# A change to a kernel

A Trainium2 kernel in raw Bass. Each change is traced through the code before it is run; then its result is given, and at the end why.

## The inputs

From the reference program:

~~~python
D_MODEL = 1024
BATCH = 1
SEQ = 256
DEPTH = 2
GRID_W = 64
CTX_LEN = 256
HEAD_DIM = 64
N_SLOTS = D_MODEL // HEAD_DIM
CONV_CH = D_MODEL // 2
CONV_W = 3
NA_HEADS = N_SLOTS // 2
NA_ROWS = 8
NA_COLS = 16
SWA_HEADS = N_SLOTS // 2
SWA_KV_HEADS = max(1, SWA_HEADS // 4)
SWA_WINDOW = 128
BLOCK = 128
DIFF_HEADS = N_SLOTS // 4
D_FF = 256 * math.ceil(8 * D_MODEL / 3 / 256)
N_EXPERTS = 8
TOP_K = 2
D_FF_EXPERT = D_FF // 2
ROPE_THETA = 10000.0
EPS = 1e-6
NEG = -1e30
N_EVEN = (DEPTH + 1) // 2
N_ODD = DEPTH // 2
NA_W = NA_HEADS * HEAD_DIM
EV_Q = 3 * CONV_CH + NA_W
EV_KV = 2 * NA_W
EV_OUT = CONV_CH + NA_W
C_Q = SWA_HEADS * HEAD_DIM
C_KV = SWA_KV_HEADS * HEAD_DIM
D_QK = DIFF_HEADS * 2 * HEAD_DIM
D_V = DIFF_HEADS * 2 * HEAD_DIM
OD_Q = C_Q + D_QK
OD_KV = 2 * C_KV + D_QK + D_V
OD_OUT = C_Q + D_V
NORM_EPS = 1e-6
D_FF_2 = 2816
CONV_CH_2 = 1024
CONV_WIDTH = 31
SSM_D_INNER = 1024
SSM_HEAD_DIM = 64
SSM_HEADS = SSM_D_INNER // SSM_HEAD_DIM
SSM_GROUPS = 2
def setup_inputs(seed=0):
    out = dict(first_inputs(seed))
    for name, value in second_inputs(seed + 1).items():
        if name != "x":
            out[name + "_2"] = value
    return out
def setup_inputs(seed=0):
    import zlib
    import numpy as np
    out = dict(_drawn_inputs(seed))
    spreads = {}
    factors = {'ev_q_g': 8.0,
     'ev_k_g': 8.0,
     'ev_rpb': 8.0,
     'od_cq_g': 8.0,
     'od_ck_g': 8.0,
     'od_sink': 8.0,
     'od_dq_g': 6.592,
     'od_dk_g': 3.808,
     'od_lam_q1': 2.892,
     'od_lam_k2': 4.086,
     'od_subln_g': 3.364,
     'conv_dw_b_2': 2.708,
     'conv_ln_b_2': 5.211,
     'ssm_conv_b_2': 3.173}
    for name, (base, spread) in spreads.items():
        noise = np.random.default_rng([zlib.crc32(name.encode()), seed]).standard_normal(out[name].shape)
        drawn = base * np.exp(spread * noise) if base else spread * noise
        out[name] = jnp.asarray(drawn.astype(out[name].dtype))
    for name, factor in factors.items():
        out[name] = (out[name] * factor).astype(out[name].dtype)
    return out
~~~

## The kernel

This version passes the check below. Parts that the changes do not touch are left out, as marked.

~~~python
from contextlib import ExitStack
import concourse.bass as bass
from concourse import mybir
import numpy as np
F32 = mybir.dt.float32
F32R = mybir.dt.float32r
ACT = mybir.ActivationFunctionType
ALU = mybir.AluOpType
AX = mybir.AxisListType
P = 128
TOK = 256
NT = TOK // P
D = 1024
KD = D // P
N = 512
HD = 64
RAWS = 4
EPS = 1e-6
LAM_INIT = 0.8 - 0.6 * float(np.exp(-0.3))
FF = 2816
# ... lines 21 to 29 left out
        self.turn = None
        self.per = 0
    def at(self, ahead=0):
# ... lines 33 to 51 left out
        self.eng, self.sem, self.plan, self.key, self.n = eng, sem, plan, key, 0
    def put(self, ins, name=None):
        ins.then_inc(self.sem, 1)
        self.n += 1
        for each in name if isinstance(name, tuple) else (name,):
            if each:
                self.plan["new"][each] = (self.key, self.n)
        return ins
    def link(self, ins, name=None):
        self.put(ins, name)
        self.eng.wait_ge(self.sem, self.n)
def constants():
    i = np.arange(P)
    ident = np.eye(P)
    upto = (i[:, None] <= i[None, :]) * 1.0
    after = (i[:, None] > i[None, :]) * 1.0
# ... lines 68 to 73 left out
    before = np.broadcast_to((e[None, :] < e[:, None]).reshape(1, -1) * 1.0, (P, EXPERTS * EXPERTS))
    iota = np.broadcast_to(np.arange(TOK + 1) * 1.0, (P, TOK + 1))
    base = np.concatenate([ident, upto, after, lat, ctx, before, pick, iota], 1)
# ... lines 77 to 79 left out
    c0 = np.clip(col - 8, 0, 64 - 16)
    near = np.where((kcol >= c0[..., None]) & (kcol < c0[..., None] + 16), 0.0, -1e30)
    band = np.where(np.abs(key - tok[..., None]) <= 128, 0.0, -1e30)
# ... lines 83 to 85 left out
    cos, sin = np.cos(ang), np.sin(ang)
# ... lines 87 to 97 left out
def program(nc, a, out, plan):
# ... lines 99 to 102 left out
    def sem(name):
        if name not in sems:
            sems[name] = ctx.enter_context(nc.semaphore(name))
        return sems[name]
    def sb(name, shape, dt=F32):
        return ctx.enter_context(nc.sbuf_tensor(name, shape, dt))
    h = sb("h", [P, NT, D])
    hc = sb("hc", [P, NT, D])
# ... lines 111 to 116 left out
    tmp = sb("tmp", [P, NT, D])
# ... lines 118 to 122 left out
    ident, upto, after = kb[:, 0:P], kb[:, P:2 * P], kb[:, 2 * P:3 * P]
    pick_lat, pick_ctx = kb[:, 3 * P:4 * P], kb[:, 4 * P:5 * P]
    before = kb[:, 5 * P:5 * P + 64]
# ... lines 126 to 132 left out
    ss = sb("ss", [P, 96])
    negm = sb("negm", [P, 64])
    den = sb("den", [P, 64])
    mhalf = sb("mhalf", [P, 96])
    few = sb("few", [P, 16])
    seed, epsc, onec, sublng, lame = few[:, 0:2], few[:, 2:3], few[:, 3:4], few[:, 4:5], few[:, 5:9]
# ... lines 139 to 161 left out
    R_E = region("e", p=([P, 2, NT, 6 * N], F32), qT=([P, 4, 2 * TOK], F32), kT=([P, 4, 2 * TOK], F32),
# ... lines 163 to 185 left out
    psum = [ctx.enter_context(nc.psum_tensor(f"bank{i}", [P, N], F32)) for i in range(8)]
    G, U, O, T = psum[0:2], psum[2:4], psum[4:6], psum[6:8]
# ... lines 188 to 222 left out
        def after(self, name):
            if not plan["dry"]:
                key, n = old[name]
                self.eng.wait_ge(sem(f"{key}_done"), n)
        def columns(self, w, k, c0, n):
            for k0 in range(0, k // P, 4):
                self.unit(tiles(w, k0, 4, c0, n), 4, n)
# ... lines 230 to 260 left out
        def step(self, between=None):
            ahead = self.until is None or self.r.n < self.until
            if ahead:
                self.half(0)
            self.used.n += 1
            if between:
                self.eng.wait_ge(sem("w_used"), twice(self.used, 0))
                between()
            if ahead:
                self.half(1)
                self.r.n += 1
            if self.beside:
                self.beside(self.steps)
                self.steps += 1
# ... lines 275 to 292 left out
        def tile_by_tile(self, xh, xl, k0, kt, n, banks, start, stop, mark=False):
# ... lines 294 to 376 left out
        units = [tiles(w, k, 4, j * N, n) for j, n in enumerate(widths(FF)) for w in (w1, w3) for k in (0, 4)]
        units += [tiles(w2, k0, kt, c * N, N) for c in range(2) for k0, kt in down_spans(FF, c)]
        g = 0
        for at, src in enumerate(units):
# ... lines 381 to 554 left out
    class Engine:
        def __init__(self, eng, key):
            self.eng, self.key = eng, key
            self.chain = Chain(eng, sem(f"{key}_done"), plan, key)
            self.put, self.link = self.chain.put, self.chain.link
            self.outs = Count()
        def after(self, *names):
            for name in names:
                if plan["dry"]:
                    continue
# ... lines 565 to 579 stand in the diff
            done = 0
            for xh, xl, k in xs:
# ... lines 582 to 588 left out
            e.outs.n += 1
# ... lines 590 to 597 stand in the diff
                    post(c // N, banks)
                    e.eng.sem_inc(sem("out_done"), 1)
# ... lines 600 to 602 left out
                for t in range(NT):
                    ins = nc.scalar.activation(to(t, c, n), banks[t][:, 0:n], ACT.Copy,
                                               scale=scale(t) if scale else 1.0)
                ins.then_inc(sem("out_done"), 1)
            for u in range(k // P // 4):
                if post and c + N >= cols_ and u == k // P // 4 - 1:
                    s.last(lambda done: post(1, banks, done))
                    e.eng.sem_inc(sem("out_done"), 1)
                    continue
                s.step(take if u == k // P // 4 - 1 else None)
            e.outs.n += 1
# ... lines 614 to 620 stand in the diff
                    s.last(lambda done: post(1, banks, done))
# ... lines 622 to 633 left out
    def root_pool(e, tag, c0, c1, width, dep):
        e.after(dep)
        s_ = ss[:, c0:c1]
        e.link(nc.gpsimd.tensor_scalar(s_, s_, 1.0 / width, EPS, ALU.mult, ALU.add))
        e.link(nc.gpsimd.tensor_tensor(s_, s_, mhalf[:, c0:c1], ALU.pow), tag + ":root")
# ... lines 639 to 644 left out
    xf = y[:, :, :].rearrange("p t d -> p (t d)").rearrange("p (k c) -> p k c", k=KD)
# ... lines 646 to 650 left out
        pairs = [G, U, O]
# ... lines 652 to 673 left out
    def norm_dve(e, src, tag, to=None):
# ... lines 675 to 698 left out
        taken = {None: (), "ffn": (1,), "proj": ((e.outs.n - 1) % 3,)}[posted]
        first = e.outs.n % 3 if tag[:3] == "in_" else 0
# ... lines 701 to 704 left out
        def turn(t, half):
            e.after(f"{of}:h{t}{half}")
            for k in range(4):
                ins = nc.tensor.transpose(banks[t][half][:, k * P:k * P + P],
                                          h[:, t, (4 * half + k) * P:(4 * half + k) * P + P], ident)
            e.put(ins, f"{tag}:xT{t}{half}")
# ... lines 711 to 716 left out
        s.needs[(0, 0)] = lambda: e.after(f"{tag}:x00")
        s.needs[(1, 0)] = second_tile
        s.needs[(0, 4)] = lambda: e.after(f"{tag}:x01")
        s.needs[(1, 4)] = lambda: e.after(f"{tag}:x11")
# ... lines 721 to 764 left out
    def follow(e, s, tag, pairs=4):
# ... lines 766 to 793 left out
        for n, (row, to) in enumerate(vec_sums(p)):
# ... lines 795 to 802 left out
        p, row = (st, 3 + st)[group // 2], group % 2
# ... lines 804 to 810 left out
        at = 0
# ... lines 812 to 843 left out
        part = 2 + 3 * g
# ... lines 845 to 861 left out
        e.eng.wait_ge(sem("out_done"), outs + c + 1)
# ... lines 863 to 870 left out
    def resid_dve(e, hh, tag, outs=None, banks=GATES):
        e.after(tag + ":gate")
        if outs is not None:
            e.eng.wait_ge(sem("out_done"), outs)
# ... lines 875 to 895 left out
        for tile, row, src in prm_src:
# ... lines 897 to 943 left out
        for g, part in enumerate((2, 5)):
# ... lines 945 to 947 left out
            e.eng.wait_ge(sem("out_done"), e.outs.n - 2)
        bank = (G, U, O)[e.outs.n % 3][0]
        for k0 in (0, 4):
# ... lines 951 to 967 left out
                e.eng.wait_ge(sem("out_done"), 2)
# ... lines 969 to 974 left out
        e.eng.wait_ge(sem("out_done"), 4)
# ... lines 976 to 979 left out
            e.eng.wait_ge(sem("out_done"), e.outs.n - 1)
# ... lines 981 to 984 left out
        bank = (G, U, O)[e.outs.n % 3][0]
        part, c0 = c // 2, c * N % D
        to = {0: mr[0:4, c0:c0 + N], 1: mr[0:4, D + c0:D + c0 + N], 2: gates[0:4, 0, c0:c0 + N],
              3: late_rows[0:4, c0:c0 + N], 4: late_rows[0:4, D + c0:D + c0 + N],
              5: gates[0:4, 1, c0:c0 + N]}[part]
        def take():
            nc.scalar.activation(to, bank[0:4, :], ACT.Copy).then_inc(sem("out_done"), 1)
# ... lines 992 to 1004 left out
        scale, shift = modulated(0, 0, 0)
# ... lines 1006 to 1014 left out
    def mod_columns_dve(e, i, gain, cols_, name, bank=None):
# ... lines 1016 to 1042 left out
    def cut_pair(e, name, b, of=None):
        of = xf if of is None else of
# ... lines 1045 to 1048 left out
    class Early:
# ... lines 1050 to 1069 left out
        def cut_dve(self, e, s, r):
            e.after(f"{self.tag}:xe{r}")
            e.eng.wait_ge(sem("w_used"), twice(s.used, 0))
# ... lines 1073 to 1077 left out
    def cut_x(e, name, pairs, dep):
        for b in pairs:
            e.after(dep(b))
            cut_pair(e, name, b)
    prob = [tmp[:, i, 0:N] for i in range(2)]
# ... lines 1083 to 1089 stand in the diff
            it = items[i]
            if ready:
                ready(e, i)
            if i >= 2:
                e.eng.wait_ge(sem("exp_done"), base + i - 1)
            bank = SC[i % 2]
            n = it["n"]
            adds = it["adds"]
# ... lines 1098 to 1101 left out
        def outputs(i):
            it = items[i]
            e.eng.wait_ge(sem("probT_done"), base + i + 1)
# ... lines 1105 to 1110 left out
            ins.then_inc(sem("out_ready"), 1)
        scores(0)
        for i in range(last):
            if i + 1 < last:
                scores(i + 1)
# ... lines 1116 to 1126 stand in the diff
        def take(i):
            e.eng.wait_ge(sem("prob_turned"), base + i + 1)
            if i >= 2:
                e.eng.wait_ge(sem("out_ready"), base + i - 1)
            n = items[i]["n"]
            nc.vector.tensor_copy(probT[i % 2][:, 0:n], PT[i % 2][:, 0:n]).then_inc(sem("probT_done"), 1)
# ... lines 1133 to 1139 stand in the diff
                nc.vector.tensor_reduce(col, SC[i % 2][:, 0:it["n"]], AX.X, ALU.max, negate=True)\
                    .then_inc(sem("max_done"), 1)
            if i >= 1:
                take(i - 1)
            if every:
                every(i)
        take(len(items) - 1)
    def attn_act(e, base, items, also=None):
        for i, it in enumerate(items):
            if also:
                also(i)
            e.eng.wait_ge(sem("max_done"), base + i + 1)
            if i >= 2:
                e.eng.wait_ge(sem("prob_turned"), base + i - 1)
            nc.scalar.activation(prob[i % 2][:, 0:it["n"]], SC[i % 2][:, 0:it["n"]], ACT.Exp,
                                 bias=negm[:, i:i + 1], accum_out=den[:, i:i + 1]).then_inc(sem("exp_done"), 1)
    def paired(ap, half):
        return ap.rearrange("p (j s d) -> p j s d", s=2, d=HD)[:, :, half, :]
    def over(col_ap, heads, width):
        return col_ap.rearrange("p (h o) -> p h o", o=1).broadcast_to([P, heads, width])
# ... lines 1160 to 1167 left out
        items = []
        for hd in range(NA_H):
# ... lines 1170 to 1179 left out
    EV_ORDER = [c * N for c in (3, 4, 0, 1, 2, 5)]
# ... lines 1181 to 1193 left out
        for hd in range(NA_H):
# ... lines 1195 to 1216 left out
        both = p_e[:, st, t, 1536:2560].rearrange("p (a h d) -> p a h d", a=2, d=HD)
# ... lines 1218 to 1237 left out
                e.eng.wait_ge(sem("out_done"), outs)
# ... lines 1239 to 1263 left out
                e.eng.wait_ge(sem("out_done"), outs + 3)
# ... lines 1265 to 1269 left out
            e.eng.wait_ge(sem("out_done"), outs + 3)
# ... lines 1271 to 1304 left out
            e.eng.wait_ge(sem("out_done"), e.outs.n - 1)
            e.put(turn_pairs((G, U, O)[(e.outs.n + 1) % 3], rows_(1), 1536), "qT_ps1")
    halves = lambda ap: ap.rearrange("p (k t) -> p k t", k=2)
# ... lines 1308 to 1333 left out
    def conv_tile_dve(e, st, b, to=None, gate=None):
        to = xf if to is None else to
# ... lines 1336 to 1353 left out
    def heads_out_dve(e, tag, n_items, base, head_at):
        e.eng.wait_ge(sem("out_ready"), base + n_items)
        e.eng.wait_ge(sem("exp_done"), base + n_items)
        e.link(nc.vector.reciprocal(den[:, 0:n_items], den[:, 0:n_items]))
        for t in range(NT):
            for half in range(2):
                r = den[:, 0:n_items].rearrange("p (h t) -> p h t", t=NT)[:, head_at(half), t:t + 1]
                e.link(nc.vector.tensor_tensor(
                    tmp[:, t, 0:N].rearrange("p (h d) -> p h d", d=HD)[:, head_at(half), :],
                    paired(psum[4 + 2 * half + t][:, :], half), r.broadcast_to([P, 4, HD]), ALU.mult), tag + ":o")
    def heads_out_pe(e, tag, rows_=lambda t: tmp[:, t, :]):
        e.after(tag + ":o")
        for b in range(4):
            for t in range(NT):
                c = (b % 2) * TOK + t * P
                ins = nc.tensor.transpose(psum[6 + b // 2][:, c:c + P], rows_(t)[:, b * P:b * P + P], ident)
        e.put(ins, tag + ":oT_ps")
    def heads_out_act(e, tag, first=4, scale=1.0):
        e.after(tag + ":oT_ps")
        for b in range(2):
            e.link(nc.scalar.activation(xf[:, first + 2 * b:first + 2 * b + 2, :].rearrange("p k t -> p (k t)"),
                                        psum[6 + b][:, :], ACT.Identity, scale=scale),
                   (f"{tag}:oT{first // 2 + b}", tag + ":oT"))
    pl, pc, sq, gain, qTo, kTo, band, rope, unit_, gcos, gsin = (
# ... lines 1378 to 1390 stand in the diff
            def take():
                for t in range(NT):
                    ins = nc.scalar.activation(y[:, t, c * N:c * N + N], banks[t][:, :], ACT.Copy)
                ins.then_inc(sem("out_done"), 1)
            s.step(take)
        e.outs.n += 2
    def window_items():
        items = []
        for hd in range(8):
            for t in range(NT):
# ... lines 1401 to 1404 left out
                items.append(dict(n=2 * TOK, q=qTo[half, hd // 2, t * P:t * P + P], k=kTo[half, kv, :],
                                  adds=[(unit_[:, :], band[:, t, :])], v=v, o=psum[4 + 2 * kv + t][:, at:at + P]))
        return items
    def diff_items():
        items = []
        for hd in range(4):
            for i in range(2):
                for t in range(NT):
                    half = slice(i * HD, i * HD + HD)
# ... lines 1414 to 1420 stand in the diff
        side_load(e, kTo[:, 0, :], a["k_band"], "odd")
        side_load(e, rope[:, :, :, :].rearrange("p a t d -> p (a t d)"), a["k_rope"], "odd")
# ... lines 1423 to 1434 left out
        for t in range(NT):
            cos = rope[:, 0, t, :].rearrange("p (o d) -> p o d", o=1)
            sin = rope[:, 1, t, :].rearrange("p (o a b c) -> p o a b c", o=1, a=2, b=2)
# ... lines 1438 to 1443 left out
    by_head = lambda ap: ap.rearrange("p (h d) -> p h d", d=HD)
# ... lines 1445 to 1449 left out
    def odd_products_dve(e, t, parts):
        for hd, n, g in parts:
            part, at = pl[:, t, hd * HD:(hd + n) * HD], hd % 16 * HD
            cos = gcos[:, t, g, :].rearrange("p (o d) -> p o d", o=1).broadcast_to([P, n, HD])
            e.put(nc.vector.tensor_tensor(by_head(cos_part[:, at:at + n * HD]), by_head(part), cos, ALU.mult))
            quad = lambda ap: ap.rearrange("p (h a b c) -> p h a b c", a=2, b=2, c=16)
            sin = gsin[:, t, g, :].rearrange("p (o a b c) -> p o a b c", o=1, a=2, b=2)
            for b in range(2):
                e.put(nc.vector.tensor_tensor(quad(sin_part[:, at:at + n * HD])[:, :, :, b, :],
# ... lines 1459 to 1464 stand in the diff
                                       sin_part[:, at:at + n * HD], ALU.add))
    def odd_scaled_dve(e, src, t, hd, n, c, name):
        part = by_head(src[:, t, hd * HD:(hd + n) * HD])
        e.link(nc.vector.tensor_tensor(part, part, over(ss[:, c:c + n], n, HD), ALU.mult), name)
    def odd_twins_dve(e, src, t, hd, c, to, name):
        twice_ = lambda ap, w: ap.rearrange("p (h o d) -> p h o d", h=2, o=1).broadcast_to([P, 2, 2, w])
# ... lines 1471 to 1477 stand in the diff
            IN_O1.squares_act(e, i - 1)
        if i in (6, 8):
            IN_O1.out_act(e, i // 8)
        if i == 4:
            e.eng.wait_ge(sem("out_done"), outs + 2)
            for t in range(NT):
                e.put(nc.scalar.activation(sq[:, t, 0:OQ], pl[:, t, 0:OQ], ACT.Square), f"sq_q{t}")
    def odd_q_dve(e, s, i, outs):
# ... lines 1486 to 1490 left out
        if i == 4:
            e.after("odd tables")
            e.eng.wait_ge(sem("out_done"), outs + 2)
# ... lines 1494 to 1502 left out
    def odd_k_act(e, i, outs):
        if i == 0:
            e.eng.wait_ge(sem("out_done"), outs)
# ... lines 1506 to 1511 left out
        if i == 4:
            e.eng.wait_ge(sem("out_done"), outs + 2)
# ... lines 1514 to 1516 left out
        if i in (2, 4):
            e.after(f"qoT_ps{i // 4}")
            for b in range(2):
# ... lines 1520 to 1525 stand in the diff
                                       bias=epsc[:, 0:1]), "std_c")
    def odd_k_dve(e, i, outs):
        if i == 0:
            e.after("q_o:root")
            for t in range(NT):
                odd_scaled_dve(e, pl, t, 0, 16, SS_Q + 16 * t, f"q_o{t}")
# ... lines 1532 to 1545 stand in the diff
                odd_scaled_dve(e, pl, t, 20, 8, c + 4, "k_lat")
# ... lines 1547 to 1559 stand in the diff
            for t in range(NT):
                odd_scaled_dve(e, pc, t, 4, 8, SS_C + 12 * t + 4, "k_ctx")
    def odd_q_pe(e, i):
        if i < 2:
            e.after("q_o1" if i == 0 else "qoT0")
            for b in range(4):
                for t in range(NT):
# ... lines 1567 to 1646 stand in the diff
    def wide(i):
# ... lines 1648 to 1673 left out
        at = lambda i: G[0][:, 64 + 8 * i:72 + 8 * i]
# ... lines 1675 to 1762 left out
    def gather_pe(e, i, r, first=None):
# ... lines 1764 to 2023 left out
        part = slice(half * N, half * N + N)
        e.link(nc.vector.scalar_tensor_tensor(out=h[:, t, part], in0=y[:, t, part], scalar=ss[:, t:t + 1],
                                              in1=h[:, t, part], op0=ALU.mult, op1=ALU.add),
               (f"{tag}:h{t}{half}", tag + ":h"))
# ... lines 2028 to 2030 left out
        row = gates[:, i % 2, :]
# ... lines 2032 to 2072 left out
        k, at = (PE_TILES[1], i) if i < 8 else (PE_TILES[0], i - 10)
# ... lines 2074 to 2076 left out
            e.eng.wait_ge(sem("out_done"), outs + 2)
# ... lines 2078 to 2114 left out
        e.eng.wait_ge(sem("out_done"), e.outs.n)
# ... lines 2116 to 2163 left out
            e.eng.wait_ge(sem("out_done"), outs + 3 + half)
# ... lines 2165 to 2192 left out
        for half in range(2):
# ... lines 2194 to 2218 left out
        for _ in taps:
# ... lines 2220 to 2225 left out
        for half in range(2):
# ... lines 2227 to 2250 left out
    heads = lambda ap: ap.rearrange("p (h d) -> p h d", d=HD)
# ... lines 2252 to 2264 left out
        e.link(nc.scalar.activation(ABS, ABS, ACT.Exp, scale=-1.0))
        e.link(nc.scalar.activation(ABS, ABS, ACT.Ln, bias=onec[:, 0:1]))
        e.link(nc.scalar.activation(srow2[:, 1, :], srow2[:, 1, :], ACT.Exp), "a exp")
        e.eng.wait_ge(sem("out_done"), e.outs.n)
# ... lines 2269 to 2363 left out
        e.link(nc.vector.scalar_tensor_tensor(out=DT.rearrange("p t h -> p (t h)"), in0=DT.rearrange("p t h -> p (t h)"),
                                              scalar=0.0, in1=ABS.rearrange("p t h -> p (t h)"),
                                              op0=ALU.max, op1=ALU.add))
# ... lines 2367 to 2436 left out
        items = []
# ... lines 2438 to 2487 left out
            e.eng.wait_ge(sem("out_done"), e.outs.n - 1)
# ... lines 2489 to 2496 left out
        def every(i):
            if i >= 9 and (i - 9) % 8 == 0:
                raw_take((i - 9) // 8)
            for at, part in ((27, merge_low_dve), (30, merge_share_dve)):
                if i == at:
                    part(e, base, 0)
            if i in (31, 32, 34):
                merge_scale_dve(e, 0, (31, 32, 34).index(i))
            if i in (35, 36):
                merge_add_dve(e, 0, i - 34, raw_out(0))
        def raw_take(gi):
            e.eng.wait_ge(sem("out_ready"), base + 8 * gi + 8)
# ... lines 2509 to 2514 left out
        e.eng.wait_ge(sem("exp_done"), base + 24 * (t + 1))
        e.eng.wait_ge(sem("max_done"), base + 24 * (t + 1))
# ... lines 2517 to 2632 left out
    W_ITEMS, D_ITEMS, A_ITEMS = window_items(), diff_items(), dilated_items()
# ... lines 2634 to 2637 left out
    with ctx:
# ... lines 2639 to 2686 left out
        def _(g):
# ... lines 2688 to 2700 left out
            if on(3):
# ... lines 2702 to 2709 stand in the diff
                raw_pool(e, "a0")
# ... lines 2711 to 2726 left out
        def _(act):
# ... lines 2728 to 2755 left out
            if on(3):
                act.sem_inc(sem("out_done"), 2)
                e.outs.n += 2
                for st, (dst, n) in enumerate(((pl, OW), (pc, OW - OQ))):
                    s.with_(lambda i, outs=e.outs.n: (odd_q_act, odd_k_act)[st](e, i, outs))
# ... lines 2761 to 2775 stand in the diff
                router_act(e)
# ... lines 2777 to 2806 left out
        def _(dve):
# ... lines 2808 to 2823 left out
            e.eng.wait_ge(sem("out_done"), e.outs.n)
            s.with_(None)
            odd_zeros_dve(e, 1)
            for st, src in enumerate((h, hc)):
                def every(i):
                    if i in (4, 6):
                        cut_pair(e, f"cat_e{st}", (i - 4) // 2, conv1_out if st else None)
                    if i in (8, 10):
                        if st:
                            FF0.scaled_dve(e, (i - 8) // 2)
                        else:
                            context_gated_dve(e, (i - 8) // 2)
# ... lines 2836 to 2851 left out
            if on(3):
                e.outs.n += 2
                for st, n in enumerate((OW, OW - OQ)):
                    s.with_(lambda i, outs=e.outs.n: odd_k_dve(e, i, outs) if st else odd_q_dve(e, s, i, outs))
# ... lines 2856 to 2873 stand in the diff
                resid_dve(e, h, "res_o", e.outs.n)
# ... lines 2875 to 2912 left out
        def _(pe):
# ... lines 2914 to 2933 left out
            e.eng.wait_ge(sem("out_done"), e.outs.n)
            for st in range(2):
                def ready(e, i):
                    if st == 0 and i % NT == 0:
                        e.after(f"bias{i // NT}")
                e.eng.wait_ge(sem("out_done"), e.outs.n)
# ... lines 2940 to 2945 left out
            if on(2):
                e.eng.wait_ge(sem("out_done"), e.outs.n)
# ... lines 2948 to 2951 left out
            if on(3):
                e.outs.n += 2
                e.after("in_o0:xe1")
                for st, n in enumerate((OW, OW - OQ)):
                    follow(e, s, f"in_o{st}")
# ... lines 2957 to 2974 stand in the diff
            if on(4):
# ... lines 2976 to 2989 left out
            if on(6):
# ... lines 2991 to 2995 left out
                e.eng.wait_ge(sem("out_done"), e.outs.n)
# ... lines 2997 to 3028 left out
~~~

## The check

Each version is built for the chip and then run in the instruction-level simulator with its race detector on. The run must end, and the outputs must be finite and agree with the reference within bounds. A version can fail by a data race, a semaphore race, a deadlock, NaN or inf, wrong values, a read of memory that it has not written, or a refusal by the build. The simulator fills memory that was never written with NaN and refuses most reads of bytes that still belong to an earlier tile.

## Change 1, to the kernel above

~~~diff
--- before.py
+++ after.py
@@ -565,15 +565,17 @@
                 key, n = old[name]
                 self.eng.wait_ge(sem(f"{key}_done"), n)
     def blocks(cols_, order):
-        return order or range(0, cols_, N)
+        return [b if isinstance(b, tuple) else (b, min(N, cols_ - b)) for b in (order or range(0, cols_, N))]
+    def narrow_units(s, k, cols_, order):
+        units = [n for _, n in blocks(cols_, order) for _ in range(k // P // 4)]
+        s.shapes.update({s.used.n + i: (2, 2, n) for i, n in enumerate(units) if n < N})
     def project_load(ld, w, k, cols_, first=0, extra=None, order=None):
-        for i, c0 in enumerate(blocks(cols_, order)):
-            ld.columns(w, k, first + c0, min(N, cols_ - c0))
+        for i, (c0, n) in enumerate(blocks(cols_, order)):
+            ld.columns(w, k, first + c0, n)
             if extra:
                 extra(i)
     def project_pe(e, s, xs, cols_, tag, extra=None, order=None, by_tile=False):
-        for i, c in enumerate(blocks(cols_, order)):
-            n = min(N, cols_ - c)
+        for i, (c, n) in enumerate(blocks(cols_, order)):
             if e.outs.n >= 3:
                 e.eng.wait_ge(sem("out_done"), e.outs.n - 2)
             total = sum(k for _, _, k in xs)
@@ -590,8 +592,8 @@
             if extra:
                 extra(i)
     def project_act(e, s, k, cols_, to, extra=None, post=None, order=None, scale=None, roots=None):
-        for i, c in enumerate(blocks(cols_, order)):
-            n = min(N, cols_ - c)
+        narrow_units(s, k, cols_, order)
+        for i, (c, n) in enumerate(blocks(cols_, order)):
             banks = (G, U, O)[e.outs.n % 3]
             def take():
                 if post:
@@ -614,7 +616,8 @@
             if extra:
                 extra(i)
     def project_dve(e, s, k, cols_, extra=None, post=None, order=None):
-        for i, c in enumerate(blocks(cols_, order)):
+        narrow_units(s, k, cols_, order)
+        for i, (c, n) in enumerate(blocks(cols_, order)):
             banks = (G, U, O)[e.outs.n % 3]
             for u in range(k // P // 4):
                 if post and c + N >= cols_ and u == k // P // 4 - 1:
@@ -1083,7 +1086,7 @@
     probT = [tmp[:, i, N:2 * N] for i in range(2)]
     SC, PT = psum[0:2], psum[2:4]
     ITEM = Count()
-    def attn_pe(e, base, items, ready, *deps):
+    def attn_pe(e, base, items, ready, *deps, turn=None, aside=None):
         e.after(*deps)
         last = len(items)
         def scores(i):
@@ -1116,11 +1119,15 @@
             e.eng.wait_ge(sem("exp_done"), base + i + 1)
             if i >= 2:
                 e.eng.wait_ge(sem("probT_done"), base + i - 1)
+            if turn:
+                turn(e, i)
             for k in range(items[i]["n"] // P):
                 ins = nc.tensor.transpose(PT[i % 2][:, k * P:k * P + P], prob[i % 2][:, k * P:k * P + P], ident)
             ins.then_inc(sem("prob_turned"), 1)
             if i >= 1:
                 outputs(i - 1)
+            if aside:
+                aside(e, i)
         outputs(last - 1)
     def attn_dve(e, base, items, floor, *deps, every=None):
         e.after(*deps)
@@ -1133,7 +1140,7 @@
         for i, it in enumerate(items):
             e.eng.wait_ge(sem("scores"), base + i + 1)
             col = negm[:, i:i + 1]
-            if floor:
+            if floor and floor(i) is not None:
                 e.link(nc.vector.tensor_reduce(col, SC[i % 2][:, 0:it["n"]], AX.X, ALU.max, negate=True))
                 nc.vector.tensor_tensor(col, col, floor(i), ALU.min).then_inc(sem("max_done"), 1)
             else:
@@ -1378,13 +1385,16 @@
         R_O[n] for n in ("pl", "pc", "sq", "gain", "qT", "kT", "band", "rope", "one", "gcos", "gsin"))
     lamv, sink, nsink, sinke, router, vtop = small.values()
     SS_Q, SS_L, SS_C = 2, 34, 58
+    Q_PARTS, K_PARTS = ((0, 8, 0), (8, 8, 1)), ((16, 2, 2), (20, 8, 3))
     cos_part, sin_part = (flat_rows.rearrange("p k t -> p (k t)") for flat_rows in (kTo[:, 1:3, :], kTo[:, 3:5, :]))
     twin_lat, twin_ctx = sq[:, :, OQ:OQ + 4 * HD], sq[:, :, OQ + 4 * HD:OQ + 8 * HD]
-    OD_ORDER = ([c * N for c in (0, 1, 4, 2, 3)], None)
+    OD_ORDER = ([c * N for c in (0, 1, 4, 2, 3)], [(0, N), (N, N // 2), (N + N // 2, N)])
     OUT_ORDER = [(k0, c) for k0 in (0, 4) for c in range(2)]
     def odd_out_pe(e, s, k0):
         for c, banks in enumerate((G, U)):
             s.unit(xhi, xlo, k0, 4, N, banks, k0 == 0, k0 == 4)
+            if k0 == 0:
+                diff_turn_pe(e, c)
         e.outs.n += k0 // 4 * 2
     def odd_out_act(e, s):
         for c, banks in enumerate((G, U)):
@@ -1414,7 +1424,8 @@
                     v = [pl[:, t_, 1792 + hd * P:1792 + hd * P + P] for t_ in range(NT)] + \
                         [pc[:, t_, 768 + hd * P:768 + hd * P + P] for t_ in range(NT)]
                     items.append(dict(n=2 * TOK, q=qTo[half, 4 + hd, t * P:t * P + P], k=kTo[half, 2 + hd, :],
-                                      adds=[], v=v, o=psum[4 + 2 * i + t][:, hd * P:hd * P + P]))
+                                                    adds=[], v=v, o=psum[4 + 2 * i + t][:, hd * P:hd * P + P]))
+        items[0]["o_free"] = lambda e: e.after("att_w:o")
         return items
     def odd_pool(e):
         e.after("in_o0:x")
@@ -1459,6 +1470,32 @@
                                               quad(part)[:, :, :, 1 - b, :],
                                               sin[:, :, :, b, :].broadcast_to([P, n, 2, 16]), ALU.mult))
         e.eng.wait_ge(e.chain.sem, e.chain.n)
+    def odd_keys_pool(e):
+        quad = lambda ap: ap.rearrange("p (h a b c) -> p h a b c", a=2, b=2, c=16)
+        e.after("sq_k1")
+        for t in range(NT):
+            for hd, n, g in K_PARTS:
+                part, at = pl[:, t, hd * HD:(hd + n) * HD], hd % 16 * HD
+                cos = gcos[:, t, g, :].rearrange("p (o d) -> p o d", o=1).broadcast_to([P, n, HD])
+                e.put(nc.gpsimd.tensor_tensor(by_head(cos_part[:, at:at + n * HD]), by_head(part), cos, ALU.mult))
+                sin = gsin[:, t, g, :].rearrange("p (o a b c) -> p o a b c", o=1, a=2, b=2)
+                for b in range(2):
+                    e.put(nc.gpsimd.tensor_tensor(quad(sin_part[:, at:at + n * HD])[:, :, :, b, :],
+                                                  quad(part)[:, :, :, 1 - b, :],
+                                                  sin[:, :, :, b, :].broadcast_to([P, n, 2, 16]), ALU.mult))
+            e.eng.wait_ge(e.chain.sem, e.chain.n)
+            for hd, n, _ in K_PARTS:
+                at = hd % 16 * HD
+                e.put(nc.gpsimd.tensor_tensor(pl[:, t, hd * HD:(hd + n) * HD], cos_part[:, at:at + n * HD],
+                                              sin_part[:, at:at + n * HD], ALU.add), f"k_turned{t}")
+            e.eng.wait_ge(e.chain.sem, e.chain.n)
+    def odd_gain_pool(e):
+        e.after("sq_c1")
+        for hd, n, g in ((0, 2, 2), (4, 8, 3)):
+            for t in range(NT):
+                part = by_head(pc[:, t, hd * HD:(hd + n) * HD])
+                row = gain[:, g, :].rearrange("p (o d) -> p o d", o=1).broadcast_to([P, n, HD])
+                e.link(nc.gpsimd.tensor_tensor(part, part, row, ALU.mult), "gain_c")
     def odd_turn_dve(e, t, hd, n):
         at = hd % 16 * HD
         e.link(nc.vector.tensor_tensor(pl[:, t, hd * HD:(hd + n) * HD], cos_part[:, at:at + n * HD],
@@ -1471,7 +1508,6 @@
         root = ss[:, c:c + 2].rearrange("p (h o d) -> p h o d", o=1, d=1).broadcast_to([P, 2, 2, HD])
         e.link(nc.vector.tensor_tensor(to[:, t, :].rearrange("p (h o d) -> p h o d", h=2, o=2),
                                        twice_(src[:, t, hd * HD:(hd + 2) * HD], HD), root, ALU.mult), name)
-    Q_PARTS, K_PARTS = ((0, 8, 0), (8, 8, 1)), ((16, 2, 2), (20, 8, 3))
     def odd_q_act(e, i, outs):
         if i in (1, 2):
             e.after(f"res_f1:h{i - 1}")
@@ -1520,6 +1556,10 @@
                 k = i // 4 * 4 + 2 * b
                 e.put(nc.scalar.activation(qTo[:, k:k + 2, :].rearrange("p k t -> p (k t)"), T[b][:, :], ACT.Copy),
                       f"qoT{i // 4}")
+        if i == 5:
+            e.after("dlT_ps")
+            for b in range(2):
+                e.put(nc.scalar.activation(kTo[:, 2 + 2 * b:4 + 2 * b, 0:TOK], halves(T[b][:, :]), ACT.Copy), "dlT")
         if i == 4:
             e.after("ss_c")
             e.put(nc.scalar.activation(ss[:, SS_C:SS_C + 24], ss[:, SS_C:SS_C + 24], ACT.Sqrt, scale=1.0 / HD,
@@ -1532,14 +1572,10 @@
         if i == 1:
             for t in range(NT):
                 odd_sums_dve(e, t, 12, OQ, SS_L, f"sq_k{t}", "ss_l")
-        if i in (1, 2):
-            odd_products_dve(e, i - 1, K_PARTS)
-            for hd, n, _ in K_PARTS:
-                odd_turn_dve(e, i - 1, hd, n)
         if i == 2:
             lambda_dve(e)
         if i == 3:
-            e.after("k_o:root")
+            e.after("k_o:root", "k_turned1")
             for t in range(NT):
                 c = SS_L + 12 * t
                 odd_twins_dve(e, pl, t, 16, c, twin_lat, None)
@@ -1547,13 +1583,7 @@
         if i == 4:
             for t in range(NT):
                 odd_sums_dve(e, t, 12, 0, SS_C, f"sq_c{t}", "ss_c")
-            for t in range(NT):
-                for hd, n, g in ((0, 2, 2), (4, 8, 3)):
-                    part = by_head(pc[:, t, hd * HD:(hd + n) * HD])
-                    row = gain[:, g, :].rearrange("p (o d) -> p o d", o=1).broadcast_to([P, n, HD])
-                    e.link(nc.vector.tensor_tensor(part, part, row, ALU.mult))
-        if i == 5:
-            e.after("std_c")
+            e.after("std_c", "gain_c")
             e.link(nc.vector.reciprocal(ss[:, SS_C:SS_C + 24], ss[:, SS_C:SS_C + 24]))
             for t in range(NT):
                 odd_twins_dve(e, pc, t, 0, SS_C + 12 * t, twin_ctx, "twin_ctx")
@@ -1567,80 +1597,170 @@
                     c, k = (b % 2) * TOK + t * P, (4 * i + b) * P
                     ins = nc.tensor.transpose(T[b // 2][:, c:c + P], pl[:, t, k:k + P], ident)
             e.put(ins, f"qoT_ps{i}")
-    def odd_k_pe(e):
-        e.eng.wait_ge(sem("out_done"), e.outs.n)
-        e.after("k_lat")
-        for b in range(2):
-            for t in range(NT):
-                nc.tensor.transpose(psum[b][:, t * P:t * P + P], twin_lat[:, t, b * P:b * P + P], ident)
+    def odd_lat_pe(e):
+        e.after("k_lat", "qoT1")
         for b in range(4):
             for t in range(NT):
-                at = 1280 + b * P
-                nc.tensor.transpose(psum[2 + b][:, t * P:t * P + P], pl[:, t, at:at + P], ident)
-        e.after("twin_ctx")
+                at, c = 1280 + b * P, b % 2 * TOK + t * P
+                ins = nc.tensor.transpose(T[b // 2][:, c:c + P], pl[:, t, at:at + P], ident)
+        e.put(ins, "dlT_ps")
+    def key_banks(e):
+        pairs = [G, U, O]
+        pairs.pop((e.outs.n - 1) % 3)
+        return pairs
+    def odd_k_pe(e):
+        twins, diffs = key_banks(e)
+        e.eng.wait_ge(sem("out_done"), e.outs.n - 1)
+        e.after("k_lat", "twin_ctx")
         for b in range(2):
-            for t in range(NT):
-                ins = nc.tensor.transpose(psum[b][:, TOK + t * P:TOK + t * P + P], twin_ctx[:, t, b * P:b * P + P],
-                                          ident)
+            for i, of in enumerate((twin_lat, twin_ctx)):
+                for t in range(NT):
+                    c = i * TOK + t * P
+                    ins = nc.tensor.transpose(twins[b][:, c:c + P], of[:, t, b * P:b * P + P], ident)
         e.put(ins, "ckT_ps")
         e.after("k_ctx")
-        for b in (1, 0, 2, 3):
+        for b in range(4):
             for t in range(NT):
-                at = 256 + b * P
-                ins = nc.tensor.transpose(psum[2 + b][:, TOK + t * P:TOK + t * P + P], pc[:, t, at:at + P], ident)
-            e.put(ins, f"dkT_ps{b}")
+                at, c = 256 + b * P, b % 2 * TOK + t * P
+                ins = nc.tensor.transpose(diffs[b // 2][:, c:c + P], pc[:, t, at:at + P], ident)
+        e.put(ins, "dkT_ps")
+        e.eng.wait_ge(sem("out_done"), e.outs.n)
     def odd_k_out(e):
+        twins, diffs = key_banks(e)
         e.after("ckT_ps")
         for b in range(2):
-            e.put(nc.scalar.activation(kTo[:, b, :], psum[b][:, :], ACT.Copy), "ckT")
-        e.after("dkT_ps0")
-        e.put(nc.scalar.activation(kTo[:, 2, :], psum[2][:, :], ACT.Copy), "dkT0")
+            e.put(nc.scalar.activation(kTo[:, b, :], twins[b][:, :], ACT.Copy), "ckT")
         e.after("lam dots")
         e.link(nc.scalar.activation(lame[:, 2:4], lame[:, 0:2], ACT.Exp), "lam exp")
     def odd_k_take(e):
-        for b in (1, 2, 3):
-            e.after(f"dkT_ps{b}")
-            e.put(nc.vector.tensor_copy(kTo[:, 2 + b, :], psum[2 + b][:, :]), "dkT")
+        twins, diffs = key_banks(e)
+        e.after("dkT_ps")
+        for b in range(2):
+            e.put(nc.vector.tensor_copy(kTo[:, 2 + 2 * b:4 + 2 * b, TOK:2 * TOK], halves(diffs[b][:, :])), "dkT")
     def lambda_dve(e):
         for i in range(2):
             pr = lamv[:, 2 * i * HD:2 * i * HD + HD]
             e.link(nc.vector.tensor_tensor(pr, pr, lamv[:, (2 * i + 1) * HD:(2 * i + 2) * HD], ALU.mult))
             e.link(nc.vector.tensor_reduce(lame[:, i:i + 1], pr, AX.X, ALU.add), "lam dots")
         e.link(nc.vector.tensor_scalar(sublng[:, :], cols[:, 1, 104:105], 1.0 - LAM_INIT, None, ALU.mult), "sublng")
+    W_END, W_TURNS, D_HALF = 16, (20, 22), 24
+    def odd_floor(i):
+        return nsink[:, i // NT:i // NT + 1] if i < W_END else None
     def window_sinks_dve(e, base):
-        e.eng.wait_ge(sem("exp_done"), base + 16)
-        e.eng.wait_ge(sem("max_done"), base + 16)
+        e.eng.wait_ge(sem("exp_done"), base + W_END)
+        e.eng.wait_ge(sem("max_done"), base + W_END)
         two = lambda ap: ap.rearrange("p (h t) -> p h t", t=NT)
         e.link(nc.vector.tensor_tensor(two(sinke[:, :]), two(negm[:, 0:16]), over(sink[:, :], 8, NT), ALU.add),
                "sink args")
-        e.after("sink exps")
-        e.link(nc.vector.tensor_tensor(den[:, 0:16], den[:, 0:16], sinke[:, :], ALU.add))
     def window_sinks_act(e):
         e.after("sink args")
         e.link(nc.scalar.activation(sinke[:, :], sinke[:, :], ACT.Exp), "sink exps")
-    def diff_out_dve(e, base):
-        e.eng.wait_ge(sem("out_ready"), base + 16)
-        e.eng.wait_ge(sem("exp_done"), base + 16)
-        e.after("lam exp")
-        e.link(nc.vector.tensor_tensor(lame[:, 0:1], lame[:, 2:3], lame[:, 3:4], ALU.subtract))
-        e.link(nc.vector.tensor_scalar(lame[:, 0:1], lame[:, 0:1], -1.0, -LAM_INIT, ALU.mult, ALU.add))
+    def window_out_dve(e, base):
+        e.after("sink exps")
+        e.link(nc.vector.tensor_tensor(den[:, 0:16], den[:, 0:16], sinke[:, :], ALU.add))
         e.link(nc.vector.reciprocal(den[:, 0:16], den[:, 0:16]))
-        r = den[:, 0:16].rearrange("p (h i t) -> p h i t", i=2, t=NT)
+        e.eng.wait_ge(sem("out_ready"), base + W_END)
+        for t in range(NT):
+            for half in range(2):
+                at = slice(4 * half, 4 * half + 4)
+                r = den[:, 0:16].rearrange("p (h t) -> p h t", t=NT)[:, at, t:t + 1]
+                e.link(nc.vector.tensor_tensor(by_head(hc[:, t, 0:N])[:, at, :], paired(psum[4 + 2 * half + t][:, :], half),
+                                               r.broadcast_to([P, 4, HD]), ALU.mult), "att_w:o")
+    def odd_ready(e, i):
+        if i == W_END:
+            e.after("dlT")
+    def odd_aside_pe(e, i):
+        if i in W_TURNS:
+            b = W_TURNS.index(i)
+            for k in range(2):
+                for t in range(NT):
+                    at, c = (2 * b + k) * P, k * TOK + t * P
+                    ins = nc.tensor.transpose(PT[(i - 1) % 2][:, c:c + P], hc[:, t, at:at + P], ident)
+            e.put(ins, f"att_w:oT_ps{b}")
+    def odd_turn_pe(e, i):
+        if i - 1 in W_TURNS:
+            e.after(f"att_w:oT{W_TURNS.index(i - 1)}")
+    def odd_also_act(e, i):
+        if i == W_END + 1:
+            window_sinks_act(e)
+        if i - 2 in W_TURNS:
+            b = W_TURNS.index(i - 2)
+            e.after(f"att_w:oT_ps{b}")
+            e.put(nc.scalar.activation(xf[:, 2 * b:2 * b + 2, :].rearrange("p k t -> p (k t)"), PT[(i - 3) % 2][:, :],
+                                       ACT.Copy), f"att_w:oT{b}")
+    def odd_every_dve(e, base):
+        def every(i):
+            if i == W_END:
+                window_sinks_dve(e, base)
+            if i == W_END + 1:
+                window_out_dve(e, base)
+            if i in (25, 28):
+                cut_x(e, "cat_o", (i // 28,), lambda b: f"att_w:oT{b}")
+            if i in (26, 27):
+                if i == 26:
+                    diff_shares_dve(e, base, 0)
+                diff_scale_dve(e, 0, i - 26)
+            if i == 29:
+                diff_add_dve(e, 0)
+            if i in (30, 31):
+                diff_squares_dve(e, 0, i - 30)
+        return every
+    diff_other = (y[:, 1, 0:N], tmp[:, 0, 0:N])
+    diff_head = lambda half, t: hc[:, t, N + 2 * P * half:N + 2 * P * half + 2 * P]
+    two_heads = lambda ap: ap.rearrange("p (h d) -> p h d", d=P)
+    def diff_shares_dve(e, base, half):
+        e.eng.wait_ge(sem("out_ready"), base + D_HALF + 8 * half)
+        e.eng.wait_ge(sem("exp_done"), base + D_HALF + 8 * half)
+        if half == 0:
+            e.after("lam exp")
+            e.link(nc.vector.tensor_tensor(lame[:, 0:1], lame[:, 2:3], lame[:, 3:4], ALU.subtract))
+            e.link(nc.vector.tensor_scalar(lame[:, 0:1], lame[:, 0:1], -1.0, -LAM_INIT, ALU.mult, ALU.add))
+        own = den[:, W_END + 8 * half:W_END + 8 * half + 8]
+        e.link(nc.vector.reciprocal(own, own))
+        r = own.rearrange("p (h i t) -> p h i t", i=2, t=NT)
         e.link(nc.vector.tensor_scalar(r[:, :, 1, :], r[:, :, 1, :], lame[:, 0:1], None, ALU.mult))
-        heads = lambda ap: ap.rearrange("p (h d) -> p h d", d=P)
-        for t in range(NT):
-            for i in range(2):
-                e.link(nc.vector.tensor_tensor(heads(tmp[:, t, i * N:i * N + N]), heads(psum[4 + 2 * i + t][:, :]),
-                                               r[:, :, i, t:t + 1].broadcast_to([P, 4, P]), ALU.mult))
-            e.link(nc.vector.tensor_tensor(tmp[:, t, 0:N], tmp[:, t, 0:N], tmp[:, t, N:2 * N], ALU.add), "diff")
-        for t in range(NT):
-            e.link(nc.vector.tensor_tensor(tmp[:, t, N:2 * N], tmp[:, t, 0:N], tmp[:, t, 0:N], ALU.mult))
-            e.link(nc.vector.tensor_reduce(ss[:, t * 4:t * 4 + 4], heads(tmp[:, t, N:2 * N]), AX.X, ALU.add),
-                   "subln:ss")
-        e.after("subln:root")
-        for t in range(NT):
-            e.link(nc.vector.tensor_tensor(heads(tmp[:, t, 0:N]), heads(tmp[:, t, 0:N]),
-                                           over(ss[:, t * 4:t * 4 + 4], 4, P), ALU.mult), "att_d:o")
+    def diff_scale_dve(e, half, t):
+        r = den[:, W_END + 8 * half:W_END + 8 * half + 8].rearrange("p (h i t) -> p h i t", i=2, t=NT)
+        for i, to in enumerate((diff_head(half, t), diff_other[half][:, t * 2 * P:t * 2 * P + 2 * P])):
+            e.link(nc.vector.tensor_tensor(two_heads(to), two_heads(psum[4 + 2 * i + t][:, 2 * P * half:2 * P * half + 2 * P]),
+                                           r[:, :, i, t:t + 1].broadcast_to([P, 2, P]), ALU.mult), f"diff taken{half}")
+    def diff_add_dve(e, half):
+        for t in range(NT):
+            own = diff_head(half, t)
+            e.link(nc.vector.tensor_tensor(own, own, diff_other[half][:, t * 2 * P:t * 2 * P + 2 * P], ALU.add))
+    def diff_squares_dve(e, half, t):
+        own, at = diff_other[half][:, t * 2 * P:t * 2 * P + 2 * P], 4 * half + 2 * t
+        e.link(nc.vector.tensor_tensor(own, diff_head(half, t), diff_head(half, t), ALU.mult))
+        e.link(nc.vector.tensor_reduce(ss[:, at:at + 2], two_heads(own), AX.X, ALU.add), f"subln{half}:ss")
+    def diff_finish_dve(e, half):
+        e.after(f"subln{half}:root")
+        for t in range(NT):
+            own, at = two_heads(diff_head(half, t)), 4 * half + 2 * t
+            e.link(nc.vector.tensor_tensor(own, own, over(ss[:, at:at + 2], 2, P), ALU.mult), f"att_d:o{half}")
+    def diff_out_dve(e, s, base):
+        diff_finish_dve(e, 0)
+        diff_shares_dve(e, base, 1)
+        for t in range(NT):
+            diff_scale_dve(e, 1, t)
+        diff_add_dve(e, 1)
+        for t in range(NT):
+            diff_squares_dve(e, 1, t)
+        s.step()
+        diff_finish_dve(e, 1)
+        cut_x(e, "cat_o", (2,), lambda b: f"att_d:oT{b}")
+        s.step()
+        cut_x(e, "cat_o", (3,), lambda b: f"att_d:oT{b}")
+    def diff_turn_pe(e, half):
+        e.after(f"att_d:o{half}", "diff taken1")
+        for k in range(2):
+            for t in range(NT):
+                c = k * TOK + t * P
+                ins = nc.tensor.transpose(psum[6 + half][:, c:c + P], diff_head(half, t)[:, k * P:k * P + P], ident)
+        e.put(ins, f"att_d:oT_ps{half}")
+    def diff_turn_act(e, half):
+        e.after(f"att_d:oT_ps{half}", "sublng")
+        e.put(nc.scalar.activation(xf[:, 4 + 2 * half:6 + 2 * half, :].rearrange("p k t -> p (k t)"), psum[6 + half][:, :],
+                                   ACT.Identity, scale=sublng[:, 0:1]), f"att_d:oT{2 + half}")
     mhi, mlo, xmhi, xmlo, ohi, olo, sel, selT, mask, kept, turn, order, slot_of, weight, share, ids = R_M.values()
     flatM = lambda ap: ap.rearrange("p k t -> p (k t)")
     pairs8 = lambda ap: ap.rearrange("p (e j) -> p e j", j=EXPERTS)
@@ -2702,8 +2822,11 @@
                 gates1_copy_pool(e)
                 odd_pool(e)
                 root_pool(e, "q_o", SS_Q, SS_Q + 32, HD, "ss_q")
+                odd_keys_pool(e)
                 root_pool(e, "k_o", SS_L, SS_L + 24, HD, "ss_l")
-                root_pool(e, "subln", 0, 8, P, "subln:ss")
+                odd_gain_pool(e)
+                for half in range(2):
+                    root_pool(e, f"subln{half}", 4 * half, 4 * half + 4, P, f"subln{half}:ss")
             if on(4):
                 norm_pool(e, "moe")
             if on(5):
@@ -2761,15 +2884,11 @@
                     project_act(e, s, D, n, lambda t, c, w: dst[:, t, c:c + w], order=OD_ORDER[st])
                 s.with_(None)
                 odd_k_out(e)
-                attn_act(e, ATT0[2], W_ITEMS)
-                window_sinks_act(e)
-                heads_out_act(e, "att_w", 0)
-                attn_act(e, ATT0[3], D_ITEMS)
+                attn_act(e, ATT0[2], W_ITEMS + D_ITEMS, lambda i: odd_also_act(e, i))
                 expert_shapes(s, 4)
-                s.step()
-                s.step()
-                e.after("sublng")
-                heads_out_act(e, "att_d", 4, sublng[:, 0:1])
+                for half in range(2):
+                    s.step()
+                    diff_turn_act(e, half)
                 odd_out_act(e, s)
             if on(4):
                 norm_act(e, h, "moe", lambda k: scal1[:, 1, k, 0:1], lambda k: mod1[:, 2, k, 0:1], "res_o:h")
@@ -2856,18 +2975,9 @@
                     project_dve(e, s, D, n, order=OD_ORDER[st])
                 s.with_(None)
                 odd_k_take(e)
-                attn_dve(e, ATT0[2], W_ITEMS, lambda i: nsink[:, i // NT:i // NT + 1])
-                window_sinks_dve(e, ATT0[2])
-                heads_out_dve(e, "att_w", 16, ATT0[2], lambda half: slice(4 * half, 4 * half + 4))
-                def window_half(i):
-                    if i in (4, 6):
-                        cut_x(e, "cat_o", ((i - 4) // 2,), lambda b: f"att_w:oT{b}")
-                attn_dve(e, ATT0[3], D_ITEMS, None, every=window_half)
-                diff_out_dve(e, ATT0[3])
+                attn_dve(e, ATT0[2], W_ITEMS + D_ITEMS, odd_floor, every=odd_every_dve(e, ATT0[2]))
                 expert_shapes(s, 4)
-                for b in range(2, 4):
-                    s.step()
-                    cut_x(e, "cat_o", (b,), lambda b: f"att_d:oT{b}")
+                diff_out_dve(e, s, ATT0[2])
                 for _ in range(2):
                     s.step()
                 e.outs.n += 2
@@ -2957,18 +3067,18 @@
                     def also(i):
                         if st:
                             odd_q_pe(e, i)
+                            if i == 1:
+                                s.needs[4] = lambda: odd_lat_pe(e)
                         elif i == 0:
                             pe.wait_ge(sem("y_done"), f.ys.n)
                         elif i in (2, 3):
                             IN_O1.turn_pe(e, i - 2)
                     project_pe(e, s, [(xhi, xlo, KD)], n, f"in_o{st}", also, OD_ORDER[st])
                 odd_k_pe(e)
-                attn_pe(e, ATT0[2], W_ITEMS, None, "ckT", "dkT", "dkT0", "qoT1", "band")
-                heads_out_pe(e, "att_w")
-                attn_pe(e, ATT0[3], D_ITEMS, None, "att_w:oT")
+                attn_pe(e, ATT0[2], W_ITEMS + D_ITEMS, odd_ready, "ckT", "qoT1", "band", "dkT", turn=odd_turn_pe,
+                        aside=odd_aside_pe)
                 follow(e, s, "cat_o")
                 odd_out_pe(e, s, 0)
-                heads_out_pe(e, "att_d")
                 odd_out_pe(e, s, 4)
                 loaded(e, "gates1")
                 resid_pe(e, "res_o", None, 0)
~~~

### Trace

1. Hunks in order.
 - `blocks` returns (start, width) pairs, and `narrow_units` fills `s.shapes` on ACT and DVE.
 - `attn_pe` gains `turn` and `aside`. The `floor` test becomes per item.
 - `OD_ORDER[1]` becomes widths 512, 256, 512. `odd_out_pe` gains turns, and D item 0 gains `o_free`.
 - Key rotation and the context gain move to GpSimd, through `kTo`, `pl` and `pc`.
 - `odd_lat_pe` transposes into T, `odd_k_pe` uses two pairs from `key_banks`, and `dlT` is taken by ACT.
 - W and D attention merge into 32 items, with side work on `hc`, `xf`, `y`, `tmp`, `ss` and PT. The engine blocks are rewired.

2. Blocks. `OW - OQ` is 1280, and starts 0, 512, 768 with widths 512, 256, 512 cover it once. Loader, PE, ACT and DVE all take the same `OD_ORDER[st]`. Two units a block gives six steps, i=0..5, as before. `c + N >= cols_` matters only with `post` or `by_tile`, which are absent here. `narrow_units` keys units 2 and 3 of stream 1 from `s.used.n`. Its tuple is consumed in omitted lines, but ACT and DVE set it alike. Narrow units sit at least two places past the start, so a cut two units ahead meets the entry.

3. GpSimd keys. Are the operands legal? `pl`, `gcos`, `kTo` and `pc` are SBUF, so no PSUM operand appears. `K_PARTS` uses columns 0:128 and 256:768 of 1024-wide scratch. Products are followed by `e.eng.wait_ge(e.chain.sem, e.chain.n)`, then the adds, then another wait, which meets the Trainium skill's GPSIMD warning that consecutive Pool instructions are no barrier. DVE reads `pl` after `"k_turned1"`. DVE's query products use the same scratch earlier; Pool is behind `ss_q` and `sq_k1`, whose exact place against the query turn is in omitted lines.

4. Gain. `odd_gain_pool` waits for `sq_c1`, so it cannot change values before they are squared. ACT's squares come after its output waits. `pc` columns 0:768 are ready after blocks 0 and 1, which explains the new order. DVE waits `"std_c", "gain_c"` at i=4. ACT reaches `std_c` at its own i=4 after `qoT_ps1`, which PE issues after block 1, and `ss_c`, which DVE issued just before. The chain has no cycle.

5. `odd_lat_pe` runs from `s.needs[4]`, before the last unit. It waits `k_lat` (DVE i=3) and `qoT1` (ACT i=4). Neither needs the last unit. ACT takes `dlT` at i=5 into `kTo[:,2:6,0:256]`, over the rotation scratch, but `k_lat` follows `k_turned1`, so the scratch is dead. T banks 6 and 7 are reused by window outputs from item 8. `ckT` is later on ACT's chain than `dlT`, and `attn_pe` waits `ckT` at entry, so the banks are free.

6. `key_banks` removes pair (n-1)%3, the last output's pair. `out_done >= n-1` frees the two others, and the final wait frees the third. DVE writes `kTo[...,256:512]` while ACT's `dlT` wrote 0:256: disjoint halves. Attention waits `ckT`, `dkT`, then `dlT` at scores(16), the first D item.

7. Handover at items 15 to 17. PE iteration 16 runs outputs(15), out_ready 16. DVE `every(16)` produces `sink args`, and ACT `also(17)` gives `sink exps` before exp 17. DVE `every(17)` waits `sink exps` and out_ready 16, then reads banks 4 to 7 into `hc`. PE could start outputs(16) into bank 4 in iteration 17. `o_free` names `att_w:o` for exactly that, but its reader would be in omitted lines of `outputs`. If it is read there, DVE needs nothing later from PE, so the wait ends.

8. Borrowed PT bank. At i=20 `outputs(19)` waits probT_done 20, so PT[1] is drained; `aside` writes PT[(20-1)%2] = PT[1]. ACT copies PT[(22-3)%2] = PT[1] in `also(22)`. PE at i=21 waits `att_w:oT0` before refilling PT[1]. Does that cycle? ACT `also(22)` follows exp 21 and needs only `oT_ps0`, already issued; exp 21 needs prob_turned 20, issued too. The i=22/23/24 trip repeats this on the same bank. DVE cuts at 25 and 28 follow both copies.

9. Scratch aliases. `y[:,1,0:512]` is `xf[:,4:6]`. Its last DVE use is the squares at i=30 and 31, while `diff_turn_act(0)` overwrites it after `att_d:o0`. Window copies use `xf[:,0:4]`. `tmp[:,0,0:512]` is `prob[0]`, reused only after out_ready 32. `hc` holds window columns 0:512 and diff columns 512:1024, no overlap. `den` 16:24 is touched after exp_done 24 while ACT writes later columns. `ss` columns are 4*half+2t, matching the two root calls.

10. Early reads of diff outputs. At i=26 DVE reads banks 4 and 6, columns 0:256, after out_ready 24; at i=27 banks 5 and 7. Items 24 and 25 write banks 4 and 5, columns 256:384. Can PE still be writing? `take(25)` guarantees prob_turned 26 and out_ready 24 only, and outputs(24) comes after transposes 25. So bank 4 is unordered by semaphore at i=26; likewise bank 5 with outputs(25) at i=27. Bytes are disjoint, but the Trainium skill's PSUM page says two engines in one bank and quadrant in the same cycle collide.

11. Size of that exposure. At i=26 DVE first does a 512-column PSUM copy and several linked small operations, longer than four 128-column products. At i=27 only the copy, about 660 ns, separates prob_turned 27 from the read of bank 5, against outputs(25) issued right behind the transposes. With four-pass fp32 products the margin is near zero; with faster ones it is clear. The bytes themselves are ordered by out_ready. This stays open as a timing-dependent hazard.

12. Tail. `diff_turn_pe(0)` waits `att_d:o0` and `diff taken1`, both produced before DVE's first `s.step()`. `diff_turn_pe(1)` waits `att_d:o1`, after that step, which needs only unit 0 progress. ACT copies 2 and 3 follow its steps, and DVE cuts 2 and 3 follow those. Banks 6 and 7 were drained by `diff taken1`. The item total stays 32, so later bases hold.

13. Weighing. Values, waits and aliases close in the printed lines. The riskiest access is the DVE read of bank 5 at i=27 beside PE's item 25; byte order is closed by `out_ready` at `base + D_HALF`, bank exclusion only by duration. Dependence on the unseen `o_free` reader is second. No certain fault was found, so a pass is forecast narrowly, with a bank conflict as the main alternative.

Verdict before the run: it passes the check (chance of passing: 60 in 100).

### Result

The version failed with a data race.

~~~text
PsumBankConflict: PSUM bank conflict (core 0): DVE READ(bank4) and the earlier PE WRITE(bank4) both use PSUM bank 4, partitions 0-31, and nothing orders them: the earlier instruction is PE instruction #3917 and engine DVE is only synchronized with PE instructions through #3913.
Prior Instruction I-15601 :  PE Matmult out=[dt.float32@bank4_set+256:[[512, 128], [1, 128]]] in=[dt.float32@o_pc_set+2304:[[2560, 128], [1, 128]], dt.float32@tmp_set+896:[[2048, 128], [1, 128]]] start_tensor_calc=False stop_tensor_calc=True tile_size=(128, 128) tile_position=(0, 0)  update:S[out_ready]++1
Current Instruction I-7829 : DVE TensorTensor wait:S[dve_done]>=330 out=[dt.float32@hc_set+512:[[2048, 128], [1, 256]]] in=[dt.float32@bank4_set:[[512, 128], [1, 256]], dt.float32@den_set+16:[[64, 128], [4, 2], [0, 128]]] op=AluOpType.mult  update:S[dve_done]++1
~~~

## Trying a fix

Step 10 found this: at i=26 the DVE read of bank4 is ordered through PE #3913, but item 24's product, #3917 at bank4+256, is not. The repair needs `out_ready` at `base + 25`, then `base + 26` before i=27 reads bank 5; thus `base + i - 1`.

~~~diff
--- before.py
+++ after.py
@@ -1698,4 +1698,5 @@
                 cut_x(e, "cat_o", (i // 28,), lambda b: f"att_w:oT{b}")
             if i in (26, 27):
+                e.eng.wait_ge(sem("out_ready"), base + i - 1)
                 if i == 26:
                     diff_shares_dve(e, base, 0)
~~~

PE issues outputs(24) right after item 25's transposes, which `take(25)` already awaited, and outputs(25) likewise, so the waits end. Outputs 26 and 27, for banks 6 and 7, need `take(26)` and `take(27)`, which follow the linked reads. Later half-1 reads wait for all 32 items. The window read passed before this point, which suggests `o_free` works. The remaining risk is a fault hidden in the tail: `diff_turn_pe`, the cuts or the reuse of `hc`. Chance of passing: 84 in 100.

The patched version passed the check.

The run confirms that ordering the reads of half 0 behind `out_ready` at `base + i - 1` removes the conflict and ends without deadlock; the patched version was not run on a chip. This cures the fault with little more order than needed: the wait also stands before the small operations of `diff_shares_dve`, which read no PSUM. It gives up DVE's freedom to read beside the products of items 24 and 25. The bank 5 wait was not tested alone, and the reader of `o_free` stays unseen.

## Why change 1 failed

The PSUM page of the Trainium skill decides the case: two engines need an order per bank and quadrant, not per byte. The original kernel also put all diff heads in the same banks, but read them only after `out_ready` at `base + 16`, when all diff items were done.

A chip can be harmed too. The page reports PSUM_COLLISION and wrong reads at disjoint columns when accesses overlap. Whether they overlap here was not run.

The trace in hindsight. Step 10 reached the exact pair: "bank 4 is unordered by semaphore at i=26". Step 11 went wrong by setting durations against that finding: "longer than four 128-column products", "timing-dependent hazard". The check description says "race detector", and step 10 had already shown that no wait covers outputs(24), so no duration could supply the missing order. Step 13 then said "No certain fault was found", which contradicts step 10. It also ranked the bank 5 read at i=27 as the riskiest access, while the earlier bank 4 read is the one reported.

The bank 5 suspicion is sound by the code: outputs(25) follows the transposes of item 26, and DVE at i=27 knows only prob_turned 27 and out_ready 25, while outputs(25) gives out_ready 26. The message does not show it, and the patched version orders that read as well. The worry about `o_free` in step 7 did not materialise in either run.

To carry over. When one engine accesses part of a PSUM bank while another may still use it, list the other engine's accesses to that bank and quadrant, whatever their columns, and require semaphores that order each of them either before or after. Operation lengths are no ordering.
